# A change to a kernel

A Trainium2 kernel in Tile. Each change is traced through the code before it is run; then its result is given, and at the end why.

## The inputs

From the reference program:

~~~python
D_MODEL = 1024
BATCH = 1
SEQ = 512
DEPTH = 2
MEM_LEN = 256
MIX_WIDTH = D_MODEL
A_WIDTH = MIX_WIDTH // 2
HGRN_HEAD_DIM = 128
HGRN_HEADS = A_WIDTH // HGRN_HEAD_DIM
HGRN_CHUNK = 64
B_WIDTH = MIX_WIDTH - A_WIDTH
CONV_WIDTH = 31
C_WIDTH = MIX_WIDTH // 2
MOBA_HEAD_DIM = 64
MOBA_HEADS = C_WIDTH // MOBA_HEAD_DIM
MOBA_BLOCK = 256
MOBA_TOPK = 3
MOBA_QCHUNK = 64
D_WIDTH = MIX_WIDTH - C_WIDTH
SGU_CHUNK = 128
SGU_GROUPS = 4
SGU_GROUP_DIM = D_WIDTH // SGU_GROUPS
XA_HEADS = 4
XA_HEAD_DIM = D_MODEL // XA_HEADS
FFN_HIDDEN = ((-(-8 * D_MODEL // 3) + 255) // 256) * 256
EVEN_IN = 4 * A_WIDTH + 2 * B_WIDTH
ODD_IN = 3 * C_WIDTH + 2 * D_WIDTH
N_EVEN = (DEPTH + 1) // 2
N_ODD = DEPTH // 2
EPS = 1e-6
kernel_name = 'hybrid_hgrn2_conv_moba_sgu_trunk'
_first_inputs = setup_inputs
_narrow_inputs = setup_inputs
~~~

The reference program's inputs, by name, type and shape:

~~~text
x: float32 [1, 512, 1024]
mem: float32 [1, 256, 1024]
norm_mix: float32 [2, 1024]
norm_xattn: float32 [2, 1024]
norm_ffn: float32 [2, 1024]
mem_norm: float32 [1024]
final_norm: float32 [1024]
w_in_ab: float32 [1, 1024, 3072]
w_out_ab: float32 [1, 1024, 1024]
hgrn_lower_bounds: float32 [3, 512]
hgrn_out_norm: float32 [1, 512]
conv_dw_w: float32 [1, 31, 512]
conv_dw_b: float32 [1, 512]
conv_ln_g: float32 [1, 512]
conv_ln_b: float32 [1, 512]
w_in_cd: float32 [1, 1024, 2560]
w_out_cd: float32 [1, 1024, 1024]
sgu_ln_g: float32 [1, 512]
sgu_ln_b: float32 [1, 512]
sgu_w: float32 [1, 4, 128, 128]
sgu_b: float32 [1, 4, 128]
xa_wq: float32 [2, 1024, 1024]
xa_wkv: float32 [2, 1024, 2048]
xa_wo: float32 [2, 1024, 1024]
ffn_w_in: float32 [2, 1024, 5632]
ffn_w_out: float32 [2, 2816, 1024]
~~~

## The kernel

This version passes the check below. Parts that the changes do not touch are left out, as marked.

~~~python
from contextlib import ExitStack, nullcontext
import concourse.bass as bass
import concourse.tile as tile
from concourse import mybir
from concourse.masks import make_identity
from concourse._compat import with_exitstack
F32 = mybir.dt.float32
F32R = mybir.dt.float32r
I32 = mybir.dt.int32
AF = mybir.ActivationFunctionType
ALU = mybir.AluOpType
AX = mybir.AxisListType
P = 128
D = 1024
KT = D // P
T = 512
NT = T // P
MEM = 256
NM = MEM // P
FH = 2816
COLUMNS, _at = {}, 0
for _name, _n in (("norm_mix", 16), ("norm_xattn", 16), ("norm_ffn", 16), ("mem_norm", 8), ("final_norm", 8),
                  ("hgrn_out_norm", 4), ("conv_dw_b", 4), ("conv_ln_g", 4), ("conv_ln_b", 4), ("sgu_ln_g", 4),
                  ("sgu_ln_b", 4), ("conv_dw_w", 124)):
    COLUMNS[_name] = _at
    _at += _n
EPS = 1e-6
NEG = -3.0e38
SLOTS = 90
RAW_AHEAD = 8
SPLIT_AHEAD = 4
SPLIT_AHEAD_S = 6
SUM_AHEAD = 3
RAW_LIVE = 20
WARM = 2
POOL_CONV = 2
POOL_TAP = 1.8
DVE_TAP = 1.0
Z_LAG = 4
MOBA_S = 1.3
MOBA_T = 1.75
MOBA_LAG = 4
MOBA_AHEAD = 2
HGRN_LAG = 0
XA_Q = 1.5
XA_PV = 2.5
MOBA_O = 0.5
MOBA_PV = 3
SUM_LAG = 5.5
A_CONV = -100
A_Z = -50
A_HGRN = 100
A_MEM = -100
A_NORM = 100
class Inert:
    def __getattr__(self, name):
        return self
    def __call__(self, *args, **kwargs):
        return self
    def __getitem__(self, key):
        return self
class _Joined:
    def __init__(self, a, b):
        self.a, self.b = a, b
    def __len__(self):
        return len(self.a) + len(self.b)
    def __getitem__(self, k):
        if isinstance(k, slice):
            return (self.a + self.b)[k]
        return self.a[k] if k < len(self.a) else self.b[k - len(self.a)]
    def __iter__(self):
        return iter(self.a + self.b)
    def __contains__(self, x):
        return x in self.a or x in self.b
class Trunk:
    def __init__(self, ctx, tc, a, out, units=None):
        self.a, self.out = a, out
        self.dry = units is None
        self.units = [] if self.dry else units
        self.loads, self.raw, self.parts, self.kept = [], {}, [], {}
        self.split_at, self.load_at, self.sum_at, self.live = 0, 0, 0, 0
        self.n, self.streams, self.now, self.n_strassen = 0, [], 0.0, 0
        self.moba_done = 0
        if self.dry:
            self.nc = self.const = self.resid = self.big = self.small = Inert()
            self.psum = self.nc
            return
        self.tc, self.nc = tc, tc.nc
        pool = lambda name, bufs, **k: ctx.enter_context(tc.tile_pool(name=name, bufs=bufs, **k))
        self.const = pool("const", 1)
        self.resid = pool("resid", 1)
        self.big = pool("big", SLOTS)
        self.small = pool("small", 8)
        self.psum = pool("psum", 8, space=bass.MemoryType.PSUM)
    def uid(self, s):
        self.n += 1
        return f"{s}_{self.n}"
    def t(self, s, dt=F32):
        return self.big.tile([P, T], dt, tag="b", name=self.uid(s))
    def pair(self, s):
        return self.t(s + "h", F32R), self.t(s + "l", F32R)
    def ps(self, s):
        return self.psum.tile([P, 512], F32, tag="p", name=self.uid(s))
    def sm(self, s, n, dt=F32):
        return self.small.tile([P, n], dt, tag=f"s{n}", name=self.uid(s))
    def ahead(self, n):
        return nullcontext() if self.dry or not n else self.tc.high_priority(offset=n)
    def weave(self, stream, wait=0, ahead=0):
        self.streams.append([stream, self.now + wait, ahead])
    def tick(self, us):
        self.now += us
        for s in list(self.streams):
            if s[1] <= self.now:
                try:
                    with self.ahead(s[2]):
                        s[1] = self.now + (next(s[0]) or 0)
                except StopIteration:
                    self.streams.remove(s)
    def until(self, done):
        while not done():
            self.tick(0.5)
    def mm3(self, out, lhs, rhs, start, stop):
        seq = ((lhs[0], rhs[0]), (lhs[0], rhs[1]), (lhs[1], rhs[0]))
        for i, (w, x) in enumerate(seq):
            self.nc.tensor.matmul(out, lhsT=w, rhs=x, start=start and i == 0, stop=stop and i == 2,
                                  skip_group_check=True)
    def mm(self, out, lhs, rhs, start=True, stop=True):
        self.nc.tensor.matmul(out, lhsT=lhs, rhs=rhs, start=start, stop=stop, skip_group_check=True)
    def transpose(self, out, src):
        self.nc.tensor.transpose(out, src, self.ident)
    def his(self, *splits):
        for src, (hi, lo) in splits:
            self.nc.scalar.activation(hi, src, AF.Copy)
    def los(self, *splits):
        for src, (hi, lo) in splits:
            self.nc.vector.tensor_sub(lo, src, hi.bitcast(F32))
    def gain_his(self, *splits):
        for src, g, (hi, lo) in splits:
            self.nc.scalar.activation(hi, src, AF.Copy, scale=g)
    def gain_los(self, *splits):
        for src, g, (hi, lo) in splits:
            self.nc.vector.scalar_tensor_tensor(lo, src, g, hi.bitcast(F32), op0=ALU.mult, op1=ALU.subtract)
    def loads_of(self, i):
        item = self.units[i]
        if item[0] == "p":
            return [(i, item[1:])]
        _, unit, q, j, w, ca, cb, width = item
        names = {1: ("11",), 2: ("21",), 6: ("12", "22")}.get(q, ())
        return [((unit, n, j), (w, 2 * j + (n[0] == "2"), 1, cb if n[1] == "2" else ca, width)) for n in names]
    def load_units(self, ahead):
        while self.load_at < len(self.loads) and self.live < ahead:
            key, (w, k0, nk, c0, ncol) = self.loads[self.load_at]
            self.load_at += 1
            self.live += 1
            raw = self.t("wr")
            self.nc.sync.dma_start(raw[:, :nk * ncol].rearrange("p (k c) -> p k c", k=nk),
                                   w[k0 * P:(k0 + nk) * P, c0:c0 + ncol].rearrange("(k p) c -> p k c", p=P))
            self.raw[key] = raw
    def sums(self, i):
        item = self.units[i]
        if item[0] == "p":
            return
        _, unit, q, j, _, _, _, n = item
        nc, at = self.nc, lambda name: self.raw[unit, name, j][:, :n]
        if q in (6, 4):
            self.finish_of(self.raw[unit, "11" if q == 6 else "21", j])
        if q == 6:
            nc.vector.tensor_add(at("11"), at("11"), at("12"))
            self.raw[unit, "6", j] = self.t("w6")
            nc.vector.tensor_add(at("6"), at("11"), at("22"))
        if q == 7:
            nc.gpsimd.tensor_add(at("12"), at("12"), at("22"))
        if q == 4:
            nc.vector.tensor_add(at("21"), at("21"), at("6"))
    def sum_ahead(self, n):
        while self.sum_at < min(n, len(self.units)):
            self.load_for(self.sum_at)
            self.sums(self.sum_at)
            self.sum_at += 1
    def source(self, i):
        item = self.units[i]
        if item[0] == "p":
            self.live -= 1
            return self.raw.pop(i), item[3] * item[5]
        _, unit, q, j, _, _, _, n = item
        at = lambda name: self.raw[unit, name, j]
        if q == 6:
            return at("6"), n
        last = {5: "11", 7: "12", 4: "21", 3: "22"}.get(q)
        if last:
            self.live -= 1
            return self.raw.pop((unit, last, j)), n
        return at({1: "11", 2: "21"}[q]), n
    def first_loads(self, n):
        if not self.dry:
            if not self.loads:
                self.loads = [x for i in range(len(self.units)) for x in self.loads_of(i)]
            self.load_units(n)
    def load_for(self, i):
        while any(key not in self.raw for key, _ in self.loads_of(i)):
            self.load_units(self.live + 1)
    def split_next(self):
        item = self.units[self.split_at]
        self.load_for(self.split_at)
        self.sum_ahead(self.split_at + 1)
        raw, n = self.source(self.split_at)
        self.split_at += 1
        hi, lo = self.pair("w")
        self.his((raw[:, :n], (hi[:, :n], lo[:, :n])))
        self.parts.append([item, hi, lo, raw, n])
    def block(self, item):
        if self.dry:
            self.units.append(item)
            return self.nc, self.nc
        if not self.loads:
            self.loads = [x for i in range(len(self.units)) for x in self.loads_of(i)]
        s = item[0] == "s"
        self.load_units(RAW_LIVE if s else RAW_AHEAD)
        while not self.parts:
            self.split_next()
            self.finish_split()
        got, hi, lo, raw, n = self.parts.pop(0)
        if raw is not None:
            self.los((raw[:, :n], (hi[:, :n], lo[:, :n])))
        assert got[2 if s else 2:] == item[2:], (got, item)
        while self.split_at < len(self.units) and len(self.parts) < (SPLIT_AHEAD_S if s else SPLIT_AHEAD):
            self.split_next()
        if s and self.units[min(self.split_at + SUM_AHEAD, len(self.units) - 1)][0] == "s":
            self.sum_ahead(self.split_at + SUM_AHEAD)
        self.load_units(RAW_LIVE if s else RAW_AHEAD)
        return hi, lo
    def finish_of(self, raw):
        for part in self.parts:
            item, hi, lo, r, n = part
            if r is raw:
                self.los((r[:, :n], (hi[:, :n], lo[:, :n])))
                part[3] = None
    def unit(self, w, k0, nk, c0, ncol):
        hi, lo = self.block(("p", w, k0, nk, c0, ncol))
        shape = lambda x: x if self.dry else x[:, :nk * ncol].rearrange("p (k c) -> p k c", k=nk)
        return shape(hi), shape(lo)
    def finish_split(self):
        for part in self.parts:
            item, hi, lo, raw, n = part
            if raw is not None:
                self.los((raw[:, :n], (hi[:, :n], lo[:, :n])))
                part[3] = None
                return
    def proj_t(self, w, c0, acts, n=T, k0=0, order=None, accs=None, stop=True, size=2):
        begin = accs is None
        if begin:
            accs = [self.ps("pt") for _ in range(2)]
        groups = []
        for k in order or range(len(acts)):
            if groups and len(groups[-1]) < size and groups[-1][-1] == k - 1:
                groups[-1].append(k)
            else:
                groups.append([k])
        for gi, g in enumerate(groups):
            hi, lo = self.unit(w, k0 + g[0], len(g), c0, 256)
            for m in range(2):
                for i, k in enumerate(g):
                    s = slice(m * P, (m + 1) * P)
                    self.mm3(accs[m][:, :n], (hi[:, i, s], lo[:, i, s]), acts[k],
                             start=begin and gi == 0 and i == 0,
                             stop=stop and gi == len(groups) - 1 and i == len(g) - 1)
                    self.finish_split()
                    self.tick(3 * n / 2400)
        return accs
    def proj_tok(self, w, c0, acts, nt=NT):
        accs = [self.ps("pk") for _ in range(nt)]
        for k, (xh, xl) in enumerate(acts):
            hi, lo = self.unit(w, k, 1, c0, 512)
            for t in range(nt):
                s = slice(t * P, (t + 1) * P)
                self.mm3(accs[t], (xh[:, s], xl[:, s]), (hi[:, 0], lo[:, 0]), start=k == 0, stop=k == len(acts) - 1)
                self.finish_split()
                self.tick(0.65)
        return accs
# ... lines 280 to 296 left out
            for p in range(2):
                done(q, p, banks[home, p])
    def constants(self):
        nc, a, c = self.nc, self.a, self.const
        self.zeros = self.t("zeros")
        nc.vector.memset(self.zeros, 0.0)
        self.ident = c.tile([P, P], F32, name="ident")
        if not self.dry:
            make_identity(nc, self.ident)
        def ones(name, v, n):
            o = c.tile([P, n], F32, name=name)
            nc.vector.memset(o, v)
            return o
        self.o1024 = ones("o1024", 1.0 / 1024, 1)
        self.o512 = ones("o512", 1.0 / 512, P)
        self.o128 = ones("o128", 1.0 / 128, 1)
        self.mhalf = ones("mhalf", -0.5, 4)
        cols = a["columns"]
        self.cols = c.tile([P, cols.shape[1]], F32, name="cols")
        nc.scalar.dma_start(self.cols, cols)
        self.cw = self.cols[:, COLUMNS["conv_dw_w"]:]
    def vcol(self, name, k):
        i = COLUMNS[name] + k
        return self.cols[:, i:i + 1]
    def masks(self):
        g, c = self.nc.gpsimd, self.const
        self.tri = c.tile([P, 4, P], F32, name="tri")
        g.memset(self.tri, 1.0)
        g.affine_select(out=self.tri, in_=self.tri, compare_op=ALU.is_ge, fill=0.0, base=0,
                        pattern=[[0, 4], [1, P]], channel_multiplier=-1)
        g.memset(self.tri[0:64, :, 64:128], 0.0)
        self.rev = c.tile([P, P], F32, name="rev")
        g.memset(self.rev, 1.0)
        g.affine_select(out=self.rev, in_=self.rev, compare_op=ALU.is_ge, fill=0.0, base=-1,
                        pattern=[[-1, P]], channel_multiplier=1)
        g.memset(self.rev[64:128, 0:64], 0.0)
        self.causal = c.tile([P, T], F32, name="causal")
        g.memset(self.causal, 0.0)
        g.affine_select(out=self.causal, in_=self.causal, compare_op=ALU.is_ge, fill=NEG, base=T - P,
                        pattern=[[-1, T]], channel_multiplier=1)
    def lower_bound(self):
        nc = self.nc
        hb = [self.t("hb") for _ in range(3)]
        for i in range(3):
            nc.sync.dma_start(hb[i], self.a["hgrn_lower_bounds"][0 + i].partition_broadcast(P))
        m = self.t("hm")
        yield 12
        nc.vector.tensor_max(m, hb[0], hb[1])
        nc.vector.tensor_max(m, m, hb[2])
        for i in range(3):
            nc.vector.tensor_sub(hb[i], hb[i], m)
        yield 3
        for i in range(3):
            nc.scalar.activation(hb[i], hb[i], AF.Exp)
        yield 3
        nc.vector.tensor_add(m, hb[0], hb[1])
        nc.vector.tensor_add(m, m, hb[2])
        yield 1
        for i in range(4):
            s = slice(i * P, (i + 1) * P)
            nc.vector.reciprocal(m[:, s], m[:, s])
            yield 1
        nc.vector.tensor_mul(hb[0], hb[0], m)
        nc.vector.tensor_scalar(hb[1], hb[0], -1.0, 1.0, op0=ALU.mult, op1=ALU.add)
        self.lb, self.oml = hb[0], hb[1]
    def tok_rstd(self, ms, n, s):
        e, r = self.sm(s + "e", 4), self.sm(s + "r", 4)
        self.nc.vector.tensor_scalar(e[:, :n], ms, EPS, None, op0=ALU.add)
        self.nc.gpsimd.tensor_tensor(r[:, :n], e[:, :n], self.mhalf[:, :n], op=ALU.pow)
        return r
    def spread(self, r, n=NT):
        ps = self.ps("spread")
        for t in range(n):
            self.transpose(ps[:, t * P:(t + 1) * P], r[:, t:t + 1].to_broadcast([P, P]))
        return ps
    def colsum_tok(self, srcs, ones, n=NT):
        ps = self.ps("cst")
        for i, src in enumerate(srcs):
            for t in range(n):
                self.mm(ps[:, t:t + 1], src[:, t * P:(t + 1) * P], ones[:, :1], start=i == 0 and t == 0,
                        stop=i == len(srcs) - 1)
        return ps
    def square(self, k):
        nc = self.nc
        if self.ssum is None:
            self.ssum = self.t("ssum")
            nc.scalar.activation(self.ssum, self.x[k], AF.Square)
        else:
            sq = self.t("sq")
            nc.scalar.activation(sq, self.x[k], AF.Square)
            nc.gpsimd.tensor_add(self.ssum, self.ssum, sq)
    def new_x(self):
        self.xg, self.ssum = [None] * KT, None
        self.xc = [None] * 4
    def x_norm(self, every=True):
        self.r = self.rb = None
        yield SUM_LAG
        r = self.tok_rstd(self.colsum_tok([self.ssum], self.o1024)[:, :NT], NT, "xn")
        if every:
            yield 2
            ps = self.spread(r)
            rb = self.t("rb")
            self.nc.vector.tensor_copy(rb, ps)
            self.rb = rb
        self.r = r
    def load_x(self):
        nc = self.nc
        self.xpair = [self.resid.tile([P, 2, T], F32, name=f"x{k}", tag=f"x{k}") for k in range(KT // 2)]
# ... lines 405 to 415 left out
        for k in range(0, KT, 2):
            parts = []
            for i in (k, k + 1):
                self.xg[i] = self.pair("xg")
                parts.append((self.x[i], self.vcol("norm_mix", i), self.xg[i]))
            self.gain_his(*parts)
            self.gain_los(*parts)
        def squares():
            for k in range(KT):
                self.square(k)
                yield 1.2
            self.weave(self.x_norm(), 2.5, A_NORM)
# ... lines 428 to 430 left out
    def out_proj(self, w, acts, g, order=None, k0=0, partial=False, late=None):
# ... lines 432 to 435 left out
        def done(mp, accs):
# ... lines 437 to 445 left out
            elif g is not None:
                parts = []
                for k in pairs:
                    self.xg[k] = self.pair("xg")
                    parts.append((self.x[k], self.vcol(g[0], g[1] * KT + k), self.xg[k]))
                self.gain_his(*parts)
# ... lines 452 to 470 left out
    def combine(self, mp, g):
        nc = self.nc
        a, b = slice(0, T // 2), slice(T // 2, T)
        g0, g1, c = self.t("g0"), self.t("g1"), self.t("c56")
        for i, f in enumerate((g0, g1)):
            k = 2 * mp + i
            nc.scalar.activation(f, self.x[k], AF.Copy, scale=self.vcol(g[0], g[1] * KT + k))
        if mp % 2 == 0:
            self.c3 = self.t("c3"), self.pair("a3")
        c3, p3 = self.c3
        h = b if mp % 2 else a
        nc.vector.tensor_sub(c[:, a], g0[:, b], g1[:, b])
        nc.vector.tensor_sub(g0[:, b], g0[:, a], g0[:, b])
        nc.gpsimd.tensor_sub(c[:, b], c[:, a], g0[:, a])
        nc.gpsimd.tensor_add(c3[:, h], g1[:, a], c[:, b])
        pairs = [self.pair("xc") for _ in range(3)]
        splits = list(zip((g0, g1, c), pairs)) + [(c3[:, h], tuple(x[:, h] for x in p3))]
        self.his(*splits)
        self.los(*splits)
        part = lambda pr, s: tuple(x[:, s] for x in pr)
        self.xc[mp] = {1: part(pairs[0], a), 7: part(pairs[0], b), 2: part(pairs[1], a), 4: part(pairs[1], b),
                       5: part(pairs[2], a), 6: part(pairs[2], b), 3: part(p3, h)}
    def mem_prep(self):
        nc = self.nc
        self.mem = None
        mt = [self.t("mem") for _ in range(KT // 2)]
        halves = [slice(i * MEM, (i + 1) * MEM) for i in range(2)]
        for kp in range(KT // 2):
            nc.scalar.dma_start(mt[kp].rearrange("p (k m) -> p k m", k=2),
                                self.a["mem"][2 * kp * P:(2 * kp + 2) * P, :].rearrange("(k p) m -> p k m", p=P))
        yield 6
        sqs = [self.t("msq") for _ in range(KT // 2)]
        for kp in range(KT // 2):
            nc.scalar.activation(sqs[kp], mt[kp], AF.Square)
            if kp:
                nc.gpsimd.tensor_add(sqs[0], sqs[0], sqs[kp])
            yield 1
        acts = []
        for kp in range(KT // 2):
            hi, lo = self.pair("mg")
            parts = [(mt[kp][:, s], self.vcol("mem_norm", 2 * kp + i), (hi[:, s], lo[:, s]))
                     for i, s in enumerate(halves)]
            self.gain_his(*parts)
            yield 1
            self.gain_los(*parts)
            acts += [p[2] for p in parts]
            yield 1
        r = self.tok_rstd(self.colsum_tok([sqs[0][:, s] for s in halves], self.o1024, NM)[:, :NM], NM, "mr")
        yield 4
        rm = self.const.tile([P, NM], F32, name="rm")
        nc.vector.tensor_copy(rm, r[:, :NM])
        rmb = self.const.tile([P, MEM], F32, name="rmb")
        nc.vector.tensor_copy(rmb, self.spread(rm, NM)[:, :MEM])
        self.mem, self.mem_r = acts, (rm, rmb)
    def mem_again(self):
        nc = self.nc
        self.mem = None
        halves = [slice(i * MEM, (i + 1) * MEM) for i in range(2)]
        acts = []
        for kp in range(KT // 2):
            mt = self.t("mem")
            nc.scalar.dma_start(mt.rearrange("p (k m) -> p k m", k=2),
                                self.a["mem"][2 * kp * P:(2 * kp + 2) * P, :].rearrange("(k p) m -> p k m", p=P))
            yield 4
            hi, lo = self.pair("mg")
            parts = [(mt[:, s], self.vcol("mem_norm", 2 * kp + i), (hi[:, s], lo[:, s]))
                     for i, s in enumerate(halves)]
            self.gain_his(*parts)
            yield 1
            self.gain_los(*parts)
            acts += [p[2] for p in parts]
            yield 1
        self.mem = acts
    def mem_kv(self, l):
        nc = self.nc
        w = self.a["xa_wkv"][l]
        self.until(lambda: self.mem is not None)
        acts, (rm, rmb) = self.mem, self.mem_r
        kT = []
        for hp in range(KT // 2):
            accs = self.proj_t(w, hp * 256, acts, n=MEM)
            hi, lo = self.pair("kT")
            f = self.t("kf")
            ss = [slice(i * MEM, (i + 1) * MEM) for i in range(2)]
            for i in range(2):
                nc.vector.tensor_mul(f[:, ss[i]], accs[i][:, :MEM], rmb)
            self.his((f, (hi, lo)))
            self.los((f, (hi, lo)))
            kT += [(hi[:, s], lo[:, s]) for s in ss]
        v = [[None] * 2 for _ in range(NM)]
        for half in range(2):
            accs = self.proj_tok(w, D + half * 512, acts, nt=NM)
            parts = []
            for t in range(NM):
                v[t][half] = self.pair("vx")
                parts.append((accs[t], rm[:, t:t + 1], v[t][half]))
            self.gain_his(*parts)
            self.gain_los(*parts)
        self.kv = kT, v
    def cross_head(self, h, q, rs, nrs, o):
        nc = self.nc
        kT, v = self.kv
        halves = [slice(i * MEM, (i + 1) * MEM) for i in range(2)]
        ps = []
        def norm(p, su):
            ri = self.sm("ri", 2)
            nc.vector.reciprocal(ri, su)
            for i, s in enumerate(halves):
                nc.gpsimd.tensor_scalar(p[:, s], p[:, s], ri[:, i:i + 1], 1.0, op0=ALU.mult, op1=ALU.mult)
            ps.append(p)
        for tp in range(NT // 2):
            sc = self.ps("sc")
            for i in range(2):
                ts = slice((2 * tp + i) * P, (2 * tp + i + 1) * P)
                for k in range(2):
                    self.mm3(sc[:, halves[i]], (q[k][0][:, ts], q[k][1][:, ts]), kT[2 * h + k],
                             start=k == 0, stop=k == 1)
            mx, nb, su = (self.sm(s, 2) for s in ("mx", "nb", "su"))
            nc.vector.reduce_max(mx, sc.rearrange("p (a b) -> p a b", a=2), axis=AX.X)
            nc.vector.tensor_mul(nb, mx, nrs[:, 2 * tp:2 * tp + 2])
            p = self.t("p")
            for i, s in enumerate(halves):
                nc.scalar.activation(p[:, s], sc[:, s], AF.Exp, bias=nb[:, i:i + 1],
                                     scale=rs[:, 2 * tp + i:2 * tp + i + 1], accum_out=su[:, i:i + 1])
            yield 1.3
            norm(p, su)
        yield 1.5
        pt = [self.ps("pt") for _ in range(NM)]
        for tp in range(NT // 2):
            for i in range(2):
                for m in range(NM):
                    t = 2 * tp + i
                    self.transpose(pt[m][:, t * P:(t + 1) * P], ps[tp][:, i * MEM + m * P:i * MEM + (m + 1) * P])
            if tp == 0:
                yield 0.5
        pT = [self.pair("pT") for _ in range(NM)]
        splits = [(pt[m], pT[m]) for m in range(NM)]
        self.his(*splits)
# ... lines 609 to 612 left out
        for e in range(2):
            c = h * 256 + e * P
            half, cs = c // 512, slice(c % 512, c % 512 + P)
            for m in range(NM):
                self.mm3(ac[e], (v[m][half][0][:, cs], v[m][half][1][:, cs]), pT[m], start=m == 0, stop=m == NM - 1)
            if e == 0:
                yield 0
        out = [self.pair("o") for _ in range(2)]
        splits = [(ac[e], out[e]) for e in range(2)]
        self.his(*splits)
# ... lines 623 to 625 left out
    def cross(self, l):
# ... lines 627 to 630 left out
        for h in range(4):
            accs = self.proj_t(wq, h * 256, self.xg)
            q = [self.pair("q") for _ in range(2)]
            splits = [(accs[i], q[i]) for i in range(2)]
            self.his(*splits)
# ... lines 636 to 643 left out
    def ffn_unit(self, w, c, width, h):
        nc = self.nc
        xc, n = self.xc, width
        late, held = [], {}
        def done(q, p, bank):
            late.append((q, p, bank))
            if q != 1:
                self.until(lambda: self.r is not None)
            if self.r is not None:
                flush()
        def flush():
            for q, p, bank in late:
                evict(q, p, bank[:, :n])
            late.clear()
        def evict(q, p, bank):
# ... lines 659 to 672 left out
            elif q == 4:
                s = self.t("fs")[:, :n]
                nc.vector.scalar_tensor_tensor(s, bank, r2, held[7, p], op0=ALU.mult, op1=ALU.add)
                nc.scalar.activation(s, s, AF.Silu)
                nc.gpsimd.tensor_mul(h[p + 2], h[p + 2], s)
            else:
                h[p] = self.t("fh")[:, :n]
                nc.vector.scalar_tensor_tensor(h[p], bank, r1, held[6, p], op0=ALU.mult, op1=ALU.subtract)
                nc.gpsimd.tensor_mul(h[p], h[p], held[2, p])
        self.strassen(w, c, FH + c, width, xc, done)
    def hidden(self, h, nk, out):
        for k in range(nk):
            ps = self.ps("ht")
            for t in range(NT):
                self.transpose(ps[:, t * P:(t + 1) * P], h[t][:, k * P:(k + 1) * P])
            pr = self.pair("h")
            self.his((ps, pr))
            yield 1
            self.los((ps, pr))
            out[k] = pr
            yield 1.5
# ... lines 694 to 710 left out
    def conv(self, i, c, out):
# ... lines 712 to 716 left out
        for s in range(1, 31):
            if i < POOL_CONV:
                m = self.t("cm")
                nc.scalar.activation(m[:, s:], c[:, :T - s], AF.Copy, scale=wk(30 - s))
                nc.gpsimd.tensor_add(o[:, s:], o[:, s:], m[:, s:])
            else:
                nc.vector.scalar_tensor_tensor(o[:, s:], c[:, :T - s], wk(30 - s), o[:, s:],
# ... lines 724 to 728 left out
    def convs(self, c, out, which):
        for i in which:
            while c[i] is None:
                yield 0
            yield from self.conv(i, c[i], out)
    def conv_norm(self, cv, o):
# ... lines 735 to 749 left out
        for i in range(4):
            sqs.append(self.t("csq"))
            nc.scalar.activation(sqs[i], cv[i], AF.Square)
            if i:
                nc.gpsimd.tensor_add(sqs[0], sqs[0], sqs[i])
        yield 6
        r = self.tok_rstd(self.colsum_tok(sqs[:1], self.o512)[:, :NT], NT, "cn")
# ... lines 757 to 760 left out
        for i in range(4):
            nc.vector.tensor_mul(cv[i], cv[i], rb)
            splits.append((cv[i], self.pair("ob")))
        yield 1
        for i in range(4):
# ... lines 766 to 769 left out
        for i in range(4):
            self.los(splits[i])
            o[4 + i] = splits[i][1]
            yield 0
    def hgrn_head(self, h, q, sg, lnf, kf, kd, v, out):
        nc = self.nc
        hs = slice(h * P, (h + 1) * P)
        am = self.t("am")
        nc.gpsimd.memset(am, 0.0)
        cum = self.ps("cum")
        for t in range(NT):
# ... lines 781 to 789 left out
        at = [banks[n % 2][:, (n // 2) * P:(n // 2 + 1) * P] for n in range(7)]
        for n in range(7):
            half = slice(64 * (n % 2), 64 * (n % 2) + 64)
            self.mm(at[n], kd[n // 2][half, hs], v[n // 2][half, hs])
        nc.vector.tensor_mul(en, kfT, en)
        nc.vector.tensor_mul(q, q, ep)
# ... lines 796 to 828 left out
        nc.vector.tensor_mul(o, o, ps)
        pr = self.pair("oa")
        self.his((o, pr))
        yield 1
        self.los((o, pr))
        out[h] = pr
    def mixer0(self):
# ... lines 836 to 841 left out
        for cp in range(2):
            bb = self.proj_t(w, 2560 + cp * 256, xg, size=2)
            if cp == 0:
                aa = self.proj_t(w, 2048, xg)
                self.until(lambda: self.rb is not None)
                self.weave(self.mem_prep(), 0, A_MEM)
            s = [self.t("gb") for _ in range(2)]
            for i in range(2):
                nc.vector.tensor_mul(s[i], bb[i], self.rb)
                nc.scalar.activation(s[i], s[i], AF.Sigmoid)
            if cp:
                aa = self.proj_t(w, 2048 + cp * 256, xg)
            for i in range(2):
                c = self.t("c")
                nc.vector.tensor_mul(c, aa[i], self.rb)
                nc.vector.tensor_mul(c, c, s[i])
                cv[2 * cp + i] = c
        ff = self.proj_tok(w, 512, xg)
        kf = [self.t("f") for _ in range(NT)]
        for t in range(NT):
            nc.scalar.activation(kf[t], ff[t], AF.Sigmoid, scale=self.r[:, t:t + 1])
        lnf, kd, v = [], [], []
        def gates():
            for t in range(NT):
                nc.vector.tensor_mul(kf[t], kf[t], self.oml)
                nc.vector.tensor_add(kf[t], kf[t], self.lb)
                yield 1
            for t in range(NT):
                lnf.append(self.t("lnf"))
                nc.scalar.activation(lnf[t], kf[t], AF.Ln)
            yield 2.6
            for t in range(NT):
                nc.vector.tensor_scalar(kf[t], kf[t], -1.0, 1.0, op0=ALU.mult, op1=ALU.add)
            for t in range(NT):
                ps = self.ps("rev")
                self.mm(ps, self.rev, lnf[t])
                k = self.t("kd")
                nc.scalar.activation(k, ps, AF.Exp)
                yield 1.3
                nc.vector.tensor_mul(k, k, kf[t])
                kd.append(k)
        self.until(lambda: self.lb is not None)
        self.weave(gates(), 1)
        ii = self.proj_tok(w, 1024, xg)
        for t in range(NT):
            vt = self.t("v")
            nc.scalar.activation(vt, ii[t], AF.Copy, scale=self.r[:, t:t + 1])
            v.append(vt)
        o = [None] * KT
        for hp in range(2):
            gg = self.proj_t(w, 1536 + hp * 256, xg)
            sg, q = [], []
            for i in range(2):
                g = self.t("sg")
                nc.vector.tensor_mul(g, gg[i], self.rb)
                nc.scalar.activation(g, g, AF.Silu)
                sg.append(g)
            qq = self.proj_t(w, hp * 256, xg)
            for i in range(2):
                g = self.t("hq")
                nc.vector.tensor_mul(g, qq[i], self.rb)
                nc.scalar.activation(g, g, AF.Silu)
                q.append(g)
            self.until(lambda: len(kd) == NT)
            for i in range(2):
                self.weave(self.hgrn_head(2 * hp + i, q[i], sg[i], lnf, kf, kd, v, o), HGRN_LAG * i, A_HGRN)
        self.weave(self.conv_norm(cvo, o))
        self.mem_kv(0)
        self.until(lambda: None not in o[:4])
        self.out_proj(self.a["w_out_ab"][0], o, ("norm_xattn", 0), late=4)
    def moba_scores(self, q, k, rs, nrs, p):
        nc = self.nc
        def norm(pt, n, su):
            ri = self.sm("mri", 1)
            nc.vector.reciprocal(ri, su)
            nc.gpsimd.tensor_scalar(pt[:, :n], pt[:, :n], ri, 1.0, op0=ALU.mult, op1=ALU.mult)
        for h in range(8):
            while q[h // 2] is None or h - self.moba_done > MOBA_AHEAD:
# ... lines 920 to 924 left out
            for t in range(NT):
# ... lines 926 to 931 left out
                mx, nb, su = (self.sm(s, 1) for s in ("mmx", "mnb", "msu"))
                nc.vector.tensor_tensor_reduce(out=ps[:, :n], in0=ps[:, :n], in1=self.causal[:, T - n:], op0=ALU.add,
                                               op1=ALU.max, scale=1.0, scalar=NEG, accum_out=mx)
                nc.vector.tensor_mul(nb, mx, nrs[:, t:t + 1])
                pt = self.t("mp")
# ... lines 937 to 941 left out
    def moba(self, p, v, o):
# ... lines 943 to 945 left out
        for h in range(8):
# ... lines 947 to 956 left out
            for b, js in enumerate(((0,), (1, 3), (2,))):
# ... lines 958 to 964 left out
                self.los(*splits)
                hi, lo = self.pair("mpT")
                splits = [(ps[:, :n], (hi[:, :n], lo[:, :n]))]
                self.his(*splits)
# ... lines 969 to 982 left out
            if e == 0:
                f = self.t("mo")
            g, sides = self.t("mg"), (slice(0, 64), slice(64, 128))
            nc.scalar.copy(g[sides[e]], ac[sides[1 - e]])
            yield MOBA_O
            nc.vector.tensor_add(f[sides[e]], ac[sides[e]], g[sides[e]])
            if e:
                pr = self.pair("oc")
                self.his((f, pr))
                yield 1
                self.los((f, pr))
                o[h // 2] = pr
    def stack_v(self, v, half):
        vz = self.t("vz", F32R)
        both = vz.rearrange("p (h i d) -> p h i d", h=4, i=2)
        fs = v[:, half * 256:(half + 1) * 256].rearrange("p (h d) -> p h d", h=4)
        self.nc.scalar.activation(both[:, :, 0], fs, AF.Copy)
        self.nc.vector.tensor_sub(both[:, :, 1], fs, both[:, :, 0].bitcast(F32))
        return vz
    def sgu_constants(self):
        nc, a = self.nc, self.a
        self.sgu = None
        sbb, ws, ones = self.t("sbb"), self.t("ws"), self.t("ones")
        nc.gpsimd.dma_start(sbb, a["sgu_b"][0].rearrange("g t -> (g t)").partition_broadcast(P))
        g4 = ws.rearrange("p (g s) -> p g s", g=4)
        nc.gpsimd.dma_start(g4, a["sgu_w"])
        nc.gpsimd.memset(ones, 1.0)
        nc.gpsimd.affine_select(out=g4, in_=g4, compare_op=ALU.is_ge, fill=0.0, base=0,
                                pattern=[[0, 4], [1, P]], channel_multiplier=-1)
        yield 10
        ps = self.ps("sws")
        self.mm(ps, ones[:, :P], ws)
        yield 1
        for g in range(4):
            s = slice(g * P, (g + 1) * P)
            nc.vector.scalar_tensor_tensor(sbb[:, s], ps[:, s], self.vcol("sgu_ln_b", g), sbb[:, s],
                                           op0=ALU.mult, op1=ALU.add)
        self.sgu = ws, sbb
    def mixer1(self):
        nc, a = self.nc, self.a
        w = a["w_in_cd"][0]
        xg = self.xg
        self.weave(self.sgu_constants())
        self.weave(self.mem_again(), 20)
        q, k = [None] * 4, [None] * 4
        o = [None] * KT
        sides = slice(0, 64), slice(64, 128)
        def keys(pp):
            kk = self.proj_t(w, 512 + pp * 256, xg)
            self.until(lambda: self.rb is not None)
            for i in range(2):
                f = self.t("mk")
                nc.vector.tensor_mul(f, kk[i], self.rb)
                both, lo = [self.t("mkh", F32R) for _ in range(2)], self.t("mkl", F32R)
                for e, s in enumerate(sides):
                    self.his((f[s], (both[e][s], None)))
                    self.los((f[s], (both[e][s], lo[s])))
                for e, s in enumerate(sides):
                    self.his((f[s], (both[e][sides[1 - e]], None)))
                k[2 * pp + i] = both, lo
        def queries(pp):
            qq = self.proj_t(w, pp * 256, xg)
            for i in range(2):
                both = [self.t("mq", F32R) for _ in range(2)]
                splits = [(qq[i][s], (both[e][s], both[e][sides[1 - e]])) for e, s in enumerate(sides)]
                self.his(*splits)
                self.los(*splits)
                q[2 * pp + i] = both
        self.weave(self.x_norm(), 0, A_NORM)
        keys(0)
        rs, nrs = self.sm("mrs", 4), self.sm("mnrs", 4)
        nc.vector.tensor_scalar(rs, self.r, 0.125, None, op0=ALU.mult)
        nc.vector.tensor_scalar(nrs, self.r, -0.125, None, op0=ALU.mult)
        vv = self.proj_tok(w, 1024, xg)
        v = []
        for t in range(NT):
            f = self.t("mv")
            nc.scalar.activation(f, vv[t], AF.Copy, scale=self.r[:, t:t + 1])
            v.append(f)
# ... lines 1062 to 1082 left out
        def znorm():
            for t in range(NT):
# ... lines 1085 to 1090 left out
                nc.vector.tensor_scalar(e, mv.rearrange("p (g b) -> p g b", b=2)[:, :, 1], EPS, None, op0=ALU.add)
                nc.gpsimd.tensor_tensor(rz, e, self.mhalf, op=ALU.pow)
                yield 1.5
                for g in range(4):
# ... lines 1095 to 1099 left out
        def gates():
            for g in range(4):
                while not ready:
                    yield 0.5
                ws, sbb = self.sgu
                ps = self.ps("mix")
                for t in range(NT):
                    self.mm(ps[:, t * P:(t + 1) * P], zn[t][:, g * P:(g + 1) * P], ws[:, g * P:(g + 1) * P])
                yield 1
                m = self.t("m")
                nc.vector.scalar_tensor_tensor(
                    m.rearrange("p (a b) -> p a b", a=4), ps.rearrange("p (a b) -> p a b", a=4),
                    self.vcol("sgu_ln_g", g), sbb[:, None, g * P:(g + 1) * P].to_broadcast([P, 4, P]),
                    op0=ALU.mult, op1=ALU.add)
                nc.gpsimd.tensor_mul(m, m, us[g])
                pr = self.pair("od")
                self.his((m, pr))
                yield 1
# ... lines 1118 to 1124 left out
    def finish(self):
        nc = self.nc
        w, mp, acts, k0 = self.tail
        units = []
        def half(ts):
            accs = []
            for m in range(2):
                s = slice(m * P, (m + 1) * P)
                accs.append(self.ps("pt"))
                for u, k in enumerate(range(0, len(acts), 2)):
                    if u == len(units):
                        units.append(self.unit(w, k0 + k, min(2, len(acts) - k), mp * 256, 256))
                    hi, lo = units[u]
                    for i, (xh, xl) in enumerate(acts[k:k + 2]):
# ... lines 1139 to 1143 left out
        def norm(ts, accs):
# ... lines 1145 to 1156 left out
            for kp in (3, 0, 1, 2):
                for k in (2 * kp, 2 * kp + 1):
# ... lines 1159 to 1162 left out
                    elif kp < 2 and k % 2:
                        nc.gpsimd.tensor_mul(x, x, rb[:, :256])
                    else:
                        nc.vector.tensor_mul(x, x, ps[:, :256])
                nc.sync.dma_start(self.out[2 * kp * P:(2 * kp + 2) * P, ts].rearrange("(k p) t -> p k t", p=P),
                                  self.xpair[kp][:, :, ts])
        for h in range(2):
            ts = slice(h * 256, (h + 1) * 256)
            self.weave(norm(ts, half(ts)))
        self.until(lambda: not self.streams)
    def run(self):
        self.lb = None
        self.load_x()
        self.mixer0()
        self.cross(0)
        self.ffn(0)
        self.mixer1()
        self.cross(1)
        self.ffn(1)
        self.finish()
@with_exitstack
def trunk_kernel(ctx: ExitStack, tc: tile.TileContext, a, out):
    plan = Trunk(ctx, tc, a, out)
    plan.run()
    real = Trunk(ctx, tc, a, out, plan.units)
    with tc.manual_schedule(engines={tc.nc.tensor.engine}):
        real.run()
_INS = ['hgrn_lower_bounds', 'w_in_ab', 'w_out_ab', 'w_in_cd', 'w_out_cd', 'sgu_b',
        'xa_wq', 'xa_wkv', 'xa_wo', 'ffn_w_in', 'ffn_w_out']
def lay_out(inputs):
    import numpy as np
    arrays = {name: np.ascontiguousarray(inputs[name]) for name in _INS}
    arrays["x"] = np.ascontiguousarray(np.asarray(inputs["x"])[0].T)
    arrays["mem"] = np.ascontiguousarray(np.asarray(inputs["mem"])[0].T)
    arrays["columns"] = np.ascontiguousarray(
        np.concatenate([np.asarray(inputs[name]).reshape(-1, P) for name in COLUMNS]).T)
    arrays["sgu_w"] = np.ascontiguousarray(np.asarray(inputs["sgu_w"])[0].transpose(2, 0, 1))
    return arrays
def lay_back(out):
    import numpy as np
    return np.ascontiguousarray(out.T)[None]
def kernel(**inputs):
    import concourse.bacc as _bacc
    import concourse.tile as _tile
    from concourse import mybir as _mybir
    from concourse.bass_utils import run_bass_kernel_spmd as _run
    nc = _bacc.Bacc("TRN2", target_bir_lowering=False, num_devices=1)
    arrays, args = {}, {}
    for name, a in lay_out(inputs).items():
        arrays[f"in_{name}_dram"] = a
        args[name] = nc.dram_tensor(f"in_{name}_dram", a.shape, _mybir.dt.from_np(a.dtype), kind="ExternalInput").ap()
    out = nc.dram_tensor("out_0_dram", (D, T), _mybir.dt.float32, kind="ExternalOutput").ap()
# ... lines 1215 to 1219 left out
~~~

## The check

Each version is built for the chip and then run in the instruction-level simulator with its race detector on. The run must end, and the outputs must be finite and agree with the reference within bounds. A version can fail by a data race, a semaphore race, a deadlock, NaN or inf, wrong values, a read of memory that it has not written, or a refusal by the build. The simulator fills memory that was never written with NaN and refuses most reads of bytes that still belong to an earlier tile. Tile gives a tile its slot at its first write; tiles of one tag take their slots in the order in which the code first writes them, while other ready work may be reordered; a deadlock over slots is found when the kernel is built.

## Change 1, to the kernel above

~~~diff
--- before.py
+++ after.py
@@ -26,7 +26,9 @@
     _at += _n
 EPS = 1e-6
 NEG = -3.0e38
-SLOTS = 90
+SLOTS = 46
+RAW_SLOTS = 30
+SPLIT_SLOTS = 14
 RAW_AHEAD = 8
 SPLIT_AHEAD = 4
 SPLIT_AHEAD_S = 6
@@ -82,7 +84,7 @@
         self.n, self.streams, self.now, self.n_strassen = 0, [], 0.0, 0
         self.moba_done = 0
         if self.dry:
-            self.nc = self.const = self.resid = self.big = self.small = Inert()
+            self.nc = self.const = self.resid = self.big = self.wraw = self.wsplit = self.small = Inert()
             self.psum = self.nc
             return
         self.tc, self.nc = tc, tc.nc
@@ -90,6 +92,8 @@
         self.const = pool("const", 1)
         self.resid = pool("resid", 1)
         self.big = pool("big", SLOTS)
+        self.wraw = pool("wraw", RAW_SLOTS)
+        self.wsplit = pool("wsplit", SPLIT_SLOTS)
         self.small = pool("small", 8)
         self.psum = pool("psum", 8, space=bass.MemoryType.PSUM)
     def uid(self, s):
@@ -99,6 +103,8 @@
         return self.big.tile([P, T], dt, tag="b", name=self.uid(s))
     def pair(self, s):
         return self.t(s + "h", F32R), self.t(s + "l", F32R)
+    def w(self, s, dt=F32):
+        return self.wraw.tile([P, T], dt, tag="wr", name=self.uid(s))
     def ps(self, s):
         return self.psum.tile([P, 512], F32, tag="p", name=self.uid(s))
     def sm(self, s, n, dt=F32):
@@ -152,7 +158,7 @@
             key, (w, k0, nk, c0, ncol) = self.loads[self.load_at]
             self.load_at += 1
             self.live += 1
-            raw = self.t("wr")
+            raw = self.w("wr")
             self.nc.sync.dma_start(raw[:, :nk * ncol].rearrange("p (k c) -> p k c", k=nk),
                                    w[k0 * P:(k0 + nk) * P, c0:c0 + ncol].rearrange("(k p) c -> p k c", p=P))
             self.raw[key] = raw
@@ -166,7 +172,7 @@
             self.finish_of(self.raw[unit, "11" if q == 6 else "21", j])
         if q == 6:
             nc.vector.tensor_add(at("11"), at("11"), at("12"))
-            self.raw[unit, "6", j] = self.t("w6")
+            self.raw[unit, "6", j] = self.w("w6")
             nc.vector.tensor_add(at("6"), at("11"), at("22"))
         if q == 7:
             nc.gpsimd.tensor_add(at("12"), at("12"), at("22"))
@@ -205,7 +211,7 @@
         self.sum_ahead(self.split_at + 1)
         raw, n = self.source(self.split_at)
         self.split_at += 1
-        hi, lo = self.pair("w")
+        hi, lo = [self.wsplit.tile([P, T], F32R, tag="ws", name=self.uid("w" + x)) for x in "hl"]
         self.his((raw[:, :n], (hi[:, :n], lo[:, :n])))
         self.parts.append([item, hi, lo, raw, n])
     def block(self, item):
@@ -549,7 +555,7 @@
         kT = []
         for hp in range(KT // 2):
             accs = self.proj_t(w, hp * 256, acts, n=MEM)
-            hi, lo = self.pair("kT")
+            hi, lo = [self.w("kT" + x, F32R) for x in "hl"]
             f = self.t("kf")
             ss = [slice(i * MEM, (i + 1) * MEM) for i in range(2)]
             for i in range(2):
@@ -562,7 +568,7 @@
             accs = self.proj_tok(w, D + half * 512, acts, nt=NM)
             parts = []
             for t in range(NM):
-                v[t][half] = self.pair("vx")
+                v[t][half] = [self.w("vx" + x, F32R) for x in "hl"]
                 parts.append((accs[t], rm[:, t:t + 1], v[t][half]))
             self.gain_his(*parts)
             self.gain_los(*parts)
~~~

### Trace

1. The diff, hunk by hunk.
 - Constants: `SLOTS` goes from 90 to 46. `RAW_SLOTS = 30` and `SPLIT_SLOTS = 14` are new.
 - Dry `__init__`: `wraw` and `wsplit` become `Inert`.
 - Real `__init__`: two new pools.
 - `w()`: a tile `[P, T]`, tag "wr", from `wraw`.
 - `load_units`: the DMA target moves from tag "b" to "wr".
 - `sums`: "w6" moves to "wr".
 - `split_next`: the weight pair moves to tag "ws".
 - `mem_kv`: the kT pairs (4 x 2 tiles) and vx pairs (2 x 2 x 2 tiles) move to "wr".

2. Space. Every tile is 512 x 4 B = 2048 B per partition. Before there were 90 slots; after, 46 + 30 + 14 = 90. The bytes are equal, so no refusal for space comes from here.

3. Names and types. Is `self.w` shadowed? In `mem_kv` and `load_units`, `w` is a local, and `self.w` still resolves to the method. The dry plan gets Inert tiles from `self.wraw.tile`. `v[t][half]` is now a list, but it is read as `v[m][half][0]` and unpacked as `(hi, lo)`, and both work on a list. F32R and F32 under one tag have equal size. Engines, shapes and dtypes are unchanged.

4. How slots can fail. Tiles of one tag take slots in code order of first write, and a slot returns after the last access of its tile. If code order leaves at most N live tiles in a tag of N slots at every first write, code order itself is a valid schedule. If more than N must be live, the next first write waits for a release that lies behind it. So each tag needs its own live count; one shared pool of 90 no longer lends slots between uses.

5. Tag "ws". `block` pops one pair, then fills `parts` to `SPLIT_AHEAD_S` = 6. That is 7 pairs = 14 tiles, which meets `SPLIT_SLOTS` exactly if one popped pair is in use at a time. In `proj_t` and `proj_tok` the pair is used up before the next `unit` call, and `SPLIT_AHEAD` = 4 gives 5 pairs = 10. `finish` keeps every `units[u]` for the second half. The length of `acts` in `self.tail` is set in left-out lines, as is the body of `strassen`, so those two cases stay unsettled.

6. Tag "wr". In `mem_kv(0)` there are 8 raws (`RAW_AHEAD`), plus possibly one from `load_for`, and 8 kT + 8 vx = 16 held tiles: about 25 of 30. In strassen units `RAW_LIVE` is 20, with "w6" sums besides. The kv tiles are last read by `cross_head`, before the FFN. Nothing printed exceeds 30 here. An up-front `first_loads(n)` call is not shown.

7. Tag "b", now 46. Does the activation side fit? `mixer0` is the first heavy stretch. Tiles are counted at the point `g = self.t("sg")` in the loop `for hp in range(2)`.
 - xg: `load_x` runs `self.xg[i] = self.pair("xg")` for 8 values of i, which is 16 tiles. They are read until `qq = self.proj_t(w, hp * 256, xg)` with hp = 1, so they are live.
 - rb: 1 tile, read by every `tensor_mul(g, ..., self.rb)`.
 - Memory activations: `mem_prep` takes `self.pair("mg")` 4 times, 8 tiles. It is woven in at cp = 0.

8. Is `mem_prep` over by then? Its yields add up to 6 + 4 + 8 + 4 = 22 us. After the weave come `bb` and `aa` of cp = 1, each 4 groups x 2 x 2 = 16 ticks of 0.64 us, about 10 us. Then `ff` makes 8 x 4 ticks of 0.65, about 21 us, and `ii` as much again. So all 8 mg tiles are written before hp = 0 and are read only by `mem_kv(0)`, after the loop: live.

9. Gate tiles. `kf` has 4, `lnf` 4, `kd` 4 and `v` 4: 16 tiles. All four lists go to every `hgrn_head` call. The printed `self.mm(at[n], kd[n // 2][half, hs], v[n // 2][half, hs])` reads kd and v for each head. Heads 2 and 3 are woven only after hp = 1's `qq`. `kfT` and `cum` in that function point to reads of kf and lnf, although those exact reads are in left-out lines. `gates` writes kd before `self.until(lambda: len(kd) == NT)` lets hp = 0 pass.

10. Convolution tiles. `c = self.t("c")` fills 4 inputs, and each conv has an output that `conv_norm` reads. `conv_norm` is woven after the loop, so the four convolutions keep at least one tile each (input or output): 4 tiles, with up to 8 while taps are running. The allocation of `o` in `conv` is left out, but `cv[i]` must hold data until `conv_norm`.

11. Sum at the sg writes.
 - hp = 0: 16 + 1 + 8 + 4 (convs) = 29, plus the gate tiles. lnf and kf are complete or in progress, and v is complete, so the total nears 45, and `sg` adds 2 for 47. This is already above 46 once kd is complete, which `until` forces before the heads.
 - hp = 1: 16 + 1 + 8 + 16 + 4 = 45. Heads 0 and 1 add their inputs `sg` and `q` (4 tiles) or their outputs `self.pair("oa")` (4 tiles), plus running temporaries such as `am`. That is about 49. The two new sg tiles make about 51.

12. Correction to the hp = 0 line: if kd is not yet full when sg is written there, that count can fall below 46. The hp = 1 count does not rest on this, because `until(len(kd) == NT)` has passed by then.

13. Can a release arrive anyway? The xg tiles are freed only after the hp = 1 `qq` matmuls. The tensor engine is under `manual_schedule`, so these follow the `gg` matmuls in code order. `qq` needs PSUM banks and weight splits but no "b" slot, so some xg release could come while `sg` waits. That removes up to 16 tiles from the hp = 1 sum, provided that no tensor instruction of a woven head standing between them needs a later "b" tile. The heads' transposes and matmuls do interleave in the `qq` ticks, and their operands (`en`, `ep`, `am`, output pairs) come from "b" after the blocked sg in tag order. The tensor queue then stops at a head's matmul, in front of the remaining `qq` matmuls, and xg is never freed.

14. Other places. During the FFN, `combine` holds 3 pairs x 4 plus 2 pairs of a3, which is 28 tiles, beside hidden pairs and `held` tiles in the same 46. The deciding lines of `ffn` are left out, but the room left is 18 slots.

15. Weighing. Bytes, names, dtypes and semaphores raise nothing. Values are untouched by a move between pools, and a wrong value or a race has no printed source. The activation tag is cut to 46 while `mixer0` keeps about 51 tiles live in code order. What remains open is the left-out reads of lnf and kf and the conv allocations. The forecast is that the slots of tag "b" run out in `mixer0` and the build reports a deadlock over slots. The tight "ws" count in `finish` ranks second.

Verdict before the run: it deadlocks (chance of passing: 10 in 100).

### Result

The version deadlocked.

~~~text
DeadlockException: Deadlock detected!
Tile wh_333_1506 (needed by I-1508, InstActivation from kernel.py::139) is waiting for a slot of tag 'ws' of pool 'wsplit' (bufs=14); all of that tag's slots are held by wh_278_1249, wh_283_1276, wh_287_1299, wh_291_1323, wh_300_1356, wh_318_1431, wh_327_1473, wl_279_1250, wl_284_1277, wl_288_1300, wl_292_1324, wl_301_1357, wl_319_1432, wl_328_1474.
Tile cm_259_1150 (needed by I-1151, InstActivation from kernel.py::726) is waiting for a slot of tag 'b' of pool 'big' (bufs=46); all of that tag's slots are held by c_87_410, cv_156_669, cv_225_1013, cv_239_1063, cv_93_425, f_193_878, f_194_879, f_195_880, f_196_881, kd_223_1002, kd_227_1019, kd_233_1040, kd_235_1052, lnf_214_964, lnf_215_966, lnf_216_968, lnf_217_970, mgh_125_556, mgh_131_583, mgh_138_613, mgh_144_640, mgl_126_557, mgl_132_584, mgl_139_614, mgl_145_641, rb_83_399, v_250_1131, v_251_1133, v_252_1135, v_253_1137, xgh_11_139, xgh_13_141, xgh_15_147, xgh_17_149, xgh_19_155, xgh_ [cut]
Tile kfT_310_1388 (needed by I-1389, InstMatmult from kernel.py::136) is waiting for a slot of tag 'p' of pool 'psum' (bufs=8); all of that tag's slots are held by cum_304_1367, cum_309_1383, kfT_305_1372, pt_254_1139, pt_255_1140, pt_276_1247, pt_277_1248, pt_298_1354.
If the tiles on a line above must be live at the same time, raise bufs= for their tag or give some of them another tag.
  line 1221, in kernel: with _tile.TileContext(nc) as tc:
~~~

## Trying a fix

Steps 11 and 13 found this: tag "b" is full. The message's `cm_259_1150` meets 46 holders before the new `sg` tiles; its list is cut among the xg names. `kfT_310_1388` on "p" and `wh_333_1506` on "ws" are likely consequences. Likewise, `mixer1` puts xg and mg in "b".

~~~diff
--- before.py
+++ after.py
@@ -27,10 +27,10 @@
 EPS = 1e-6
 NEG = -3.0e38
-SLOTS = 46
+SLOTS = 50
 RAW_SLOTS = 30
-SPLIT_SLOTS = 14
-RAW_AHEAD = 8
+SPLIT_SLOTS = 10
+RAW_AHEAD = 4
 SPLIT_AHEAD = 4
-SPLIT_AHEAD_S = 6
+SPLIT_AHEAD_S = 4
 SUM_AHEAD = 3
 RAW_LIVE = 20
@@ -106,4 +106,6 @@
     def w(self, s, dt=F32):
         return self.wraw.tile([P, T], dt, tag="wr", name=self.uid(s))
+    def wpair(self, s):
+        return self.w(s + "h", F32R), self.w(s + "l", F32R)
     def ps(self, s):
         return self.psum.tile([P, 512], F32, tag="p", name=self.uid(s))
@@ -423,5 +425,5 @@
             parts = []
             for i in (k, k + 1):
-                self.xg[i] = self.pair("xg")
+                self.xg[i] = self.wpair("xg")
                 parts.append((self.x[i], self.vcol("norm_mix", i), self.xg[i]))
             self.gain_his(*parts)
@@ -453,5 +455,5 @@
                 parts = []
                 for k in pairs:
-                    self.xg[k] = self.pair("xg")
+                    self.xg[k] = (self.wpair if g[0] == "norm_mix" else self.pair)("xg")
                     parts.append((self.x[k], self.vcol(g[0], g[1] * KT + k), self.xg[k]))
                 self.gain_his(*parts)
@@ -514,5 +516,5 @@
         acts = []
         for kp in range(KT // 2):
-            hi, lo = self.pair("mg")
+            hi, lo = self.wpair("mg")
             parts = [(mt[kp][:, s], self.vcol("mem_norm", 2 * kp + i), (hi[:, s], lo[:, s]))
                      for i, s in enumerate(halves)]
@@ -539,5 +541,5 @@
                                 self.a["mem"][2 * kp * P:(2 * kp + 2) * P, :].rearrange("(k p) m -> p k m", p=P))
             yield 4
-            hi, lo = self.pair("mg")
+            hi, lo = self.wpair("mg")
             parts = [(mt[:, s], self.vcol("mem_norm", 2 * kp + i), (hi[:, s], lo[:, s]))
                      for i, s in enumerate(halves)]
~~~

Moving 16 xg and 8 mg tiles leaves 22 of the 46 holders in "b", now 50 slots. In "wr", xg ends before kT and vx need its 16 slots: 16 + 8 + 4 raws is 28 of 30. Five weight pairs fill "ws" exactly, and the total stays 90. The FFN's tiles in "b" and the pairs that `finish` keeps rest on left-out lines; either could deadlock next. Chance of passing: 62 in 100.

The patched version passed the check.

The run shows that the patch, which makes room in "b" while "p" keeps its size and "ws" shrinks, removes the deadlock for the check; the patched version was not run on a chip. The patch cures the fault, giving up load and split lookahead and putting mg and the xg of "norm_mix" in the weight pool. No hunk was tested alone. "4 raws" counts `self.live`, not tiles: `source` lowers it before `los` reads. `mixer1` only reads `xg = self.xg`; that an `out_proj` call before it makes these tiles with "norm_mix" was guessed from left-out lines.

## Why change 1 failed

The deciding rule is the stated slot rule: same-tag first writes keep code order, so a conv temporary without a slot also holds back every later first write of that tag. The tensor engine, held in code order by `manual_schedule`, stops as well, so releases that lie behind its waiting matmul cannot arrive. Before the change, one tag of 90 slots let weights and activations lend each other room in different phases.

On a chip. The build stops while the instructions are being ordered, so no program exists and nothing reaches a chip.

The trace in hindsight. Step 11 decided it, by counting xg, mg, gate and conv tiles against 46.

Step 13 gives a wrong reason for the stopped head: "their operands ... come from "b"". The message has kfT_310 waiting for a PSUM bank. Two of the held banks, pt_254 and pt_255, are likely those of `gg`, which only the blocked `sg` writes would empty.

Step 12 doubted that kd was full at hp = 0. The message settles it: kd_235 precedes v_250, so kd was full, and the stop came at cm_259, before any sg. Step 10's conv count (4 up to 8) was 5 there: one c and four cv.

Steps 9 and 10 leaned partly on left-out head and conv lines; the holder list bears them out. Step 15 ranks "ws" second; the patched version passes with 10 slots there and a shorter lookahead.

To carry over. When one shared tile tag is split into fixed tags of the same total, count the live tiles of each tag at every first write, temporaries of woven streams included. Then check whether the releases lie behind the waiting first write in its own tag's order, or behind a queue held in code order that itself waits on a slot of any tag, PSUM banks included.
